# A change to a kernel

A Trainium2 kernel in Tile. Each change is traced through the code before it is run; then its result is given, and at the end why.

## The inputs

From the reference program:

~~~python
D_MODEL = 1024
BATCH = 1
SEQ = 512
DEPTH = 1
CHUNK = 64
QBLK = 128
A_QBLK = CHUNK
HEAD_DIM = 64
A_HEADS = 8
A_DIM = A_HEADS * HEAD_DIM
IDX_HEADS = 8
IDX_DIM = 64
TOPK_MAX = 256
B_HEADS = 8
B_DIM = B_HEADS * HEAD_DIM
C_HEADS = 4
C_HEAD_DIM = 128
C_DIM = C_HEADS * C_HEAD_DIM
N_MEM = 256
N_BRANCH = 3
D_FF = ((8 * D_MODEL // 3 + 255) // 256) * 256
REL_BUCKETS = 32
REL_MAX_DIST = 128
EPS = 1e-6
SPLIT_SIZES = (A_DIM, A_DIM, A_DIM, IDX_HEADS * IDX_DIM, IDX_DIM, IDX_HEADS,
               B_DIM, B_DIM, B_DIM, C_DIM, N_BRANCH * D_MODEL)
N_IN = sum(SPLIT_SIZES)
DEPTH_2 = 2
N_A = DEPTH_2 // 2
N_B = DEPTH_2 - N_A
PLE_DIM = 256
ROPE_THETA = 10000.0
A_HEADS_2 = 4
A_DQK = 128
A_DV = 256
A_QK = A_HEADS_2 * A_DQK
A_VW = A_HEADS_2 * A_DV
A_CONV = 4
A_CHUNK = 64
A_COLS = 2 * A_QK + 3 * A_VW + 2 * A_HEADS_2
B_KV_HEADS = 4
B_HD = 128
DILATED_GROUPS = ((128, 1), (512, 4), (2048, 16))
B_GROUPS = len(DILATED_GROUPS)
B_QW = B_GROUPS * B_KV_HEADS * B_HD
def setup_inputs(seed=0):
    out = dict(first_inputs(seed))
    for name, value in second_inputs(seed + 1).items():
        if name != "x":
            out[name + "_2"] = value
    return out
def setup_inputs(seed=0):
    import zlib
    import numpy as np
    out = dict(_drawn_inputs(seed))
    spreads = {}
    factors = {'b_gate': 8.0,
     'g_mem': 8.0,
     'g_mix_post': 3.319,
     'g_ffn_pre': 3.147,
     'g_ffn_post': 4.719,
     'hnorm_a_2': 3.598,
     'norm_kv_2': 8.0,
     'knorm_2': 8.0,
     'norm_b_2': 8.0,
     'qnorm_b_2': 8.0,
     'ple_norm_2': 7.307}
    for name, (base, spread) in spreads.items():
        noise = np.random.default_rng([zlib.crc32(name.encode()), seed]).standard_normal(out[name].shape)
        drawn = base * np.exp(spread * noise) if base else spread * noise
        out[name] = __import__('jax').numpy.asarray(drawn.astype(out[name].dtype))
    for name, factor in factors.items():
        out[name] = (out[name] * factor).astype(out[name].dtype)
    return out
~~~

## The kernel

This version passes the check below. Parts that the changes do not touch are left out, as marked.

~~~python
import math
from contextlib import ExitStack
import numpy as np
import concourse.bass as bass
import concourse.tile as tile
from concourse import mybir
from concourse import bass_isa
F32 = mybir.dt.float32
F32R = mybir.dt.float32r
BF = mybir.dt.bfloat16
AF = mybir.ActivationFunctionType
OP = mybir.AluOpType
PSUM = bass.MemoryType.PSUM
RMAX = bass_isa.ReduceOp.max
T = 512
# ... lines 16 to 28 left out
NV = _o
# ... lines 30 to 68 left out
class K:
    def __init__(s, ctx, tc, A, dbg=None):
        s.ctx, s.tc, s.nc, s.A = ctx, tc, tc.nc, A
        s.dbg = dbg
# ... lines 73 to 75 left out
        s.b4 = None
    def pool(s, name, bufs=1, space=None, ctx=None):
        kw = {"space": space} if space is not None else {}
        return (ctx or s.ctx).enter_context(s.tc.tile_pool(name=name, bufs=bufs, **kw))
# ... lines 80 to 92 left out
    def act(s, out, in_, func, **kw):
        i = s.nc.scalar.activation(out, in_, func, **kw)
        s.after(i, s.fence)
        s.since.append(i)
# ... lines 97 to 102 left out
    def pre(s, *spec):
        nc = s.nc
        u = len(s.order)
        s.order.append(spec)
        raw = s.wraw.tile([128, 1024], F32, name="wraw")
        for c in ((0, 512), (512, 1024)) if u == 0 else ((0, 1024),):
            nc.sync.dma_start(raw[:, c[0]:c[1]], s.A["W"][u][:, c[0]:c[1]])
        hi = s.whp.tile([128, 1024], F32R, name="wh")
        lo = s.wlp.tile([128, 1024], F32R, name="wl")
        if u == 0:
            for c in (slice(0, 512), slice(512, 1024)):
                s.split(hi[:, c], lo[:, c], raw[:, c])
            s.ready[spec] = hi, lo
            return
        if spec[0] in ("quad", "fmg"):
            n = 2 if spec[0] == "quad" else 8
            for i in range(n):
                c = slice(1024 // n * i, 1024 // n * (i + 1))
                s.split(hi[:, c], lo[:, c], raw[:, c], s.vec(spec[-1], spec[3] * n + i))
            s.ready[spec] = hi, lo
            return
        if s.hi_dve:
            nc.vector.tensor_copy(hi, raw)
        else:
            nc.scalar.activation(hi, raw, AF.Copy)
        s.share += s.dma_share
        if s.share >= 1.0:
            s.share -= 1.0
            nc.scalar.activation(lo, raw, AF.Copy, scale=-1.0)
            nc.gpsimd.dma_start(lo, s.A["W"][u], accum_op=OP.add)
        else:
            nc.vector.tensor_tensor(lo, raw, hi.bitcast(F32), op=OP.subtract)
        s.ready[spec] = hi, lo
# ... lines 136 to 141 left out
    def fm_g(s, spec, xs, evac, n=T, m=128, cut=3, view=False):
        u = s.w(*spec)
        ps = s.dps.tile([128, T], F32, name="dps")
        po = ps.rearrange("p (i c) -> p i c", i=4) if view else ps[:m, :n]
        for k in range(8):
            s.mm3(po, s.blk(u, k, m), (xs[0][:, k, :n], xs[1][:, k, :n]), k == 0, k == 7)
            if k == cut:
                yield
        evac(ps)
        yield
    def fm(s, *args, **kw):
        for _ in s.fm_g(*args, **kw):
            pass
    def fm4_g(s, wname, c0s, xs, evac, ks=range(8), mid=None, banks=None, view=False):
        with ExitStack() as c:
            if banks:
                pt = banks()
                pss = [pt[:, T * i:T * i + T] for i in range(4)]
            else:
                pp = s.b4 or s.pool("fm4", 4, PSUM, ctx=c)
                pss = [pp.tile([128, T], F32, name="b4") for _ in range(4)]
            g = mid() if mid else iter(())
            nk = len(ks)
            pos = [p.rearrange("p (i c) -> p i c", i=4) for p in pss] if view else pss
            for i, k in enumerate(ks):
                if i % 2 == 0:
                    u = s.w("fm4", wname, tuple(c0s), tuple(ks[i:i + 2]))
                for m in range(4):
                    s.mm3(pos[m], s.blk(u, 4 * (i % 2) + m), (xs[0][:, k], xs[1][:, k]), i == 0, i == nk - 1)
                if i >= 3:
                    next(g, None)
                yield
            s.drain(g)
            for m in range(4):
                evac(m, pss[m])
    def fm4(s, *args, **kw):
        s.drain(s.fm4_g(*args, **kw))
# ... lines 179 to 181 left out
        for n, _ in enumerate(g):
# ... lines 183 to 191 left out
    def drain(g):
        for _ in g:
            pass
    def split(s, hi, lo, src, scale=None):
        nc = s.nc
        if scale is None:
            nc.scalar.activation(hi, src, AF.Copy)
            nc.vector.tensor_tensor(lo, src, hi.bitcast(F32), op=OP.subtract)
        else:
            nc.scalar.activation(hi, src, AF.Copy, scale=scale)
            nc.vector.scalar_tensor_tensor(lo, src, scale, hi.bitcast(F32), op0=OP.mult, op1=OP.subtract)
    def vec(s, name, i=0):
        return s.vecs[:, VEC[name] + i:VEC[name] + i + 1]
    def cst(s, name):
        return s.csts[:, CST[name]:CST[name] + 128]
    def silu(s, z, ps, bc, gain=None):
        nc = s.nc
        nc.vector.tensor_tensor(z, ps, bc, op=OP.mult)
        e = s.tmp.tile([128, T], F32, name="t512")
        s.act(e, z, AF.Exp, scale=-1.0)
        s.act(e, e, AF.Ln, bias=1.0)
        s.act(e, e, AF.Exp, scale=-1.0)
# ... lines 214 to 217 left out
    def ssq(s, src, n=T, eng=None):
        nc = s.nc
        with ExitStack() as c:
            sqp = s.pool("sq", 2, ctx=c)
            acc = None
            for j in range(4):
                sq = sqp.tile([128, 2, T], F32, name="sq")[:, :, :n]
                nc.scalar.activation(sq, src[:, 2 * j:2 * j + 2, :n], AF.Square)
                if acc is None:
                    acc = sq
                else:
                    (eng or nc.vector).tensor_tensor(acc, acc, sq, op=OP.add)
            S = s.tmp.tile([128, T], F32, name="t512")[:, :n]
            nc.vector.tensor_tensor(S, acc[:, 0, :], acc[:, 1, :], op=OP.add)
        return S
    def ssq_add(s, S, src):
# ... lines 234 to 237 left out
        else:
            t = s.tmp.tile([128, T], F32, name="t512")
            nc.scalar.activation(t, src, AF.Square)
            nc.vector.tensor_tensor(S[0], S[0], t, op=OP.add)
    def colsum(s, hi, lo, pool=None):
        ps = pool.tile([128, T], F32, name="ops") if pool else s.aps.tile([128, T], F32, name="aps")
        s.mm(ps, s.onesr, hi, start=True)
        s.mm(ps, s.onesr, lo, stop=True)
        return ps
    def rstd_g(s, S, n, D, bcp=None, cols=True):
        nc = s.nc
        nt = n // 128
        ps = s.aps.tile([128, T], F32, name="aps")
        bc = (bcp or s.bcp).tile([128, T], F32, name="bc")
        if not cols:
            s.mm(ps[:, :n], s.cst("ones"), S, True, True)
            s.act(bc[:, :n], ps[:, :n], AF.Ln, scale=1.0 / D, bias=s.epsc)
            s.act(bc[:, :n], bc[:, :n], AF.Exp, scale=-0.5)
# ... lines 256 to 260 left out
        nc.vector.tensor_scalar(v[:, :nt], ps[:, :nt], 1.0 / D, EPS, op0=OP.mult, op1=OP.add)
# ... lines 262 to 270 left out
    def rstd_from(s, *args, **kw):
        g = s.rstd_g(*args, **kw)
        try:
            while True:
                next(g)
        except StopIteration as e:
            return e.value
    def xsplit(s, src, g, n=T, to=None, ks=range(8)):
        hi, lo = to or s.xs
        for k in ks:
            s.split(hi[:, k, :n], lo[:, k, :n], src[:, k, :n], s.vec(g, k))
        return hi, lo
    def run(s):
        s.setup()
# ... lines 285 to 294 stand in the diff
        s.const = s.pool("const")
        s.wraw = s.pool("wraw", 2)
        s.whp = s.pool("wh", 3)
        s.wlp = s.pool("wl", 3)
# ... lines 299 to 304 left out
        s.dps = s.pool("dps", 3, PSUM)
        s.aps = s.pool("aps", 1, PSUM)
        dr = s.pool("scratch", 1, bass.MemoryType.DRAM)
        s.pw = [dr.tile([128, 8, T], F32, name="pw%d" % l) for l in range(2)]
        s.xs = (xsp.tile([128, 8, T], F32R, name="xh"), xsp.tile([128, 8, T], F32R, name="xl"))
# ... lines 310 to 320 left out
    def warm(s, n):
# ... lines 322 to 324 left out
        ps = s.aps.tile([128, T], F32, name="aps")
        for _ in range(n):
            s.mm(ps, z[:, 0:128], z[:, 0:T], True, True)
    def mixers(s):
        nc, A = s.nc, s.A
        with ExitStack() as ph:
            s.gp = s.pool("gates", 1, ctx=ph)
            s.yp = s.pool("y", 1, ctx=ph)
            s.y32 = s.pool("y32", 1, ctx=ph)
            nc.sync.dma_start(s.vecs, A["vec"])
# ... lines 335 to 338 left out
            s.pre("fm4", "w_in", tuple(iq), (0, 1))
            for k in range(1, 8):
                nc.sync.dma_start(x[:, k, :], A["x"][:, k, :])
                if k == 3:
                    s.pre("fm4", "w_in", tuple(iq), (2, 3))
# ... lines 344 to 348 left out
            s.xsplit(x, "g_mix_pre")
            s.merged = s.h
            with ExitStack() as ia:
                s.idxp = s.pool("idx", 1, ctx=ia)
                with ExitStack() as sc:
# ... lines 354 to 369 left out
            S = [None]
# ... lines 371 to 375 left out
    def post_ev(s, r, S, m, ps, prev=None):
# ... lines 377 to 382 left out
    def post_norm(s, r, S, g, gn):
        nc = s.nc
        s.mark("postnorm")
        bc, _ = s.rstd_from(S[0], T, 1024, cols=False)
        s.S = [None]
# ... lines 388 to 403 left out
    def up(s, *args):
        s.drain(s.up_g(*args))
    def up_g(s, wname, yh, yl, G, first):
# ... lines 407 to 409 left out
        def prods(m, ks):
            if m // 2 not in us:
                us[m // 2] = s.w("rows", wname, m // 2)
            if m not in pss:
                pss[m] = s.dps.tile([128, T], F32, name="dps")
            for k in ks:
                s.mm3(pss[m], s.blk(us[m // 2], 4 * (m % 2) + k), (yh[:, k], yl[:, k]), k == 0, k == 3)
# ... lines 417 to 419 left out
        for j in range(4):
            for mm in range(2):
# ... lines 422 to 426 left out
                else:
                    t = s.tmp.tile([128, T], F32, name="t512")
                    nc.vector.tensor_tensor(t, ps, G[:, m], op=OP.mult)
                    nc.gpsimd.tensor_tensor(s.merged[:, m], s.merged[:, m], t, op=OP.add)
# ... lines 431 to 433 left out
    def tokmajor_g(s, xs, wspecs, evac, ntt=4):
        with ExitStack() as c:
            pp = s.b4 or s.pool("vps", ntt, PSUM, ctx=c)
            pss = [pp.tile([128, T], F32, name="b4") for _ in range(ntt)]
# ... lines 438 to 448 left out
    def stack(s, S, src):
        nc = s.nc
        for hh in range(2):
            r, o = slice(64 * hh, 64 * hh + 64), slice(64 - 64 * hh, 128 - 64 * hh)
            nc.scalar.activation(S[hh][r], src[r], AF.Copy)
            nc.vector.tensor_tensor(S[hh][o], src[r], S[hh][r].bitcast(F32), op=OP.subtract)
    def dup(s, DH, DL, src):
        nc = s.nc
        for hh in range(2):
            r, o = slice(64 * hh, 64 * hh + 64), slice(64 - 64 * hh, 128 - 64 * hh)
            nc.scalar.activation(DH[r, hh], src[r], AF.Copy)
            nc.vector.tensor_copy(DH[o, hh], DH[r, hh].bitcast(F32))
            nc.vector.tensor_tensor(DL[r], src[r], DH[r, hh].bitcast(F32), op=OP.subtract)
    def dsa_mem(s, x, iqc):
# ... lines 463 to 467 left out
        with ExitStack() as br:
            mp = s.pool("mem", 1, ctx=br)
            mk = [mp.tile([128, 4, 256], F32R, name="mk%d" % i) for i in range(2)]
            mv = [mp.tile([128, 2, T], F32R, name="mv%d" % i) for i in range(2)]
            cq = {h: [mp.tile([128, T], F32R, name="cq%d%d" % (h, i)) for i in range(2)] for h in range(2)}
            def scaled(d, ps, b, n=T):
                t = s.tmp.tile([128, T], F32, name="t512")[:, :n]
                nc.vector.tensor_tensor(t, ps[:, :n], b[:, :n], op=OP.mult)
                s.split(d[0], d[1], t)
            mstat = {}
            with ExitStack() as c:
                wk = s.pool("iw", 2, ctx=c)
                one = s.pool("iw1", 1, ctx=c)
                iqs = [one.tile([128, T], F32R, name="iqs%d" % h) for h in range(8)]
                def ev(m, ps):
                    q = wk.tile([128, T], F32, name="q")
# ... lines 484 to 507 stand in the diff
                mem = s.gp.tile([128, 8, T], F32, name="G")[:, :, :256]
                nc.sync.dma_start(mem, A["mem"])
                s.xsplit(mem, "g_mem", 256, to=(mh, ml))
                Sm = s.ssq(mem, 256)
                def cq_g(h):
                    return s.fm_g(("fm", "w_in", 3656 + 128 * h, 128), s.xs,
                                  lambda ps: scaled(cq[h], ps, s.bc))
                def mem_g():
                    s.mark("mem")
                    def ev(t, ps):
                        s.split(mv[0][:, t], mv[1][:, t], ps, mstat["c"][:, t:t + 1])
                    def mid():
# ... lines 520 to 522 left out
                    yield from s.with_mid(s.tokmajor_g((mh, ml), ("tm", "w_mem_kv", 512), ev, 2), mid)
                    for h in range(4):
                        yield from s.fm_g(("fm", "w_mem_kv", 128 * h, 128), (mh, ml),
                                          lambda ps: scaled([k[:, h] for k in mk], ps, mstat["b"], 256), 256)
                def score_g():
# ... lines 528 to 532 left out
                    for h in range(8):
                        for t in (3, 2, 1):
# ... lines 535 to 539 left out
                            r = wk.tile([128, T], F32, name="r")
# ... lines 541 to 544 left out
                            else:
                                nc.vector.scalar_tensor_tensor(s.score[t], r[:, :n], w, s.score[t],
                                                               op0=OP.mult, op1=OP.add)
                            if t < 3:
                                yield 1
                sps = s.pool("sps", 2, PSUM, ctx=c)
                fill = mem_g()
                for _ in range(4):
                    next(fill)
                s.weave(score_g(), fill)
                s.drain(fill)
                if s.dbg: s.dbg("score3", s.score[3])
            s.mark("mem")
            yh, yl = s.ynew()
            G = s.gp.tile([128, 8, T], F32, name="G")
            with ExitStack() as c:
                wk = s.pool("memw", 2, ctx=c)
# ... lines 562 to 564 left out
                zpp = s.pool("zps", 1, PSUM, ctx=c)
                ops = s.pool("ops", 2, PSUM, ctx=c)
                sc = 128 ** -0.5
                st = {}
# ... lines 569 to 596 left out
                    op = s.dps.tile([128, T], F32, name="dps")
# ... lines 598 to 619 left out
                s.drain(fill)
# ... lines 621 to 632 left out
    def transposed(s, a, pool):
        aT = pool.tile([128, 1280], F32R, name="aTh"), pool.tile([128, 1280], F32R, name="aTl")
        for lo, n, ii, pp in ((512, 512, (1, 3), s.dps), (1024, 256, (2,), s.dps), (0, 512, (0,), s.aps)):
            ps = pp.tile([128, T], F32, name=("aps" if pp is s.aps else "dps"))
# ... lines 637 to 641 left out
            s.split(aT[0][:, lo:lo + n], aT[1][:, lo:lo + n], ps[:, :n])
        return aT
    def stick_branch(s, br):
# ... lines 645 to 647 left out
        vp = s.pool("bv", 1, ctx=br)
        v = vp.tile([128, 4, 8, 128], F32R, name="v")
        keep = vp.tile([128, 1280], BF, name="keep")
# ... lines 651 to 653 left out
        def ev(t, ps):
            p = ps.rearrange("p (h d) -> p h d", h=8)
            s.split(v[:, t, :, 0:64], v[:, t, :, 64:128], p, s.cols[:, t:t + 1])
        s.drain(s.tokmajor_g(s.xs, ("tm", "w_in", 3144), ev))
        s.gates_sigmoid(2, s.GC)
        pr = s.prp
        wk = s.pool("bw", 3, ctx=br)
        w1 = s.pool("bw1", 1, ctx=br)
        zpp = s.pool("zps", 1, PSUM, ctx=br)
        ops = s.pool("ops", 1, PSUM, ctx=br)
        pairs, st, ys = {}, {}, {}
        def proj(j):
# ... lines 666 to 677 left out
            yield from s.fm_g(("fm", "w_in", 2120 + 128 * j, 128), s.xs, evq)
            yield from s.fm_g(("fm", "w_in", 2632 + 128 * j, 128), s.xs, evk)
        def logits(h):
# ... lines 681 to 688 left out
                s.mm(o[:, n - 128:], s.sticknegb, s.identb)
            r = slice(64 * hh, 64 * hh + 64)
            for t in range(4):
                n = 128 * (t + 1)
# ... lines 693 to 705 stand in the diff
            j, hh = divmod(h, 2)
            a = st.pop(h)
            o = ops.tile([128, T], F32, name="o")
            for i in range(4):
                for p in range(2):
                    s.mm(o[:, 128 * i:], v[:, i, h], a[p][:, TOFF[i]:TOFF[i] + TW[i]], i + p == 0, i + p == 4)
            if hh == 0:
                ys[j] = s.y32.tile([128, T], F32, name="y32")
            r = slice(64 * hh, 64 * hh + 64)
            t = s.tmp.tile([128, T], F32, name="t512")
            nc.scalar.activation(t[0:64], o[64:128], AF.Copy)
            nc.vector.tensor_tensor(ys[j][r], o[0:64], t[0:64], op=OP.add)
            if hh:
                if s.dbg: s.dbg("attB%d" % j, ys[j])
                s.split(s.yB[0][:, j], s.yB[1][:, j], ys[j])
# ... lines 721 to 735 left out
        def fill():
            for j in range(1, 4):
# ... lines 738 to 742 left out
                if j == 2:
                    for _ in range(2):
                        yield next(g)
            yield from g
            yield from s.dsa_proj(0)
        s.drain(proj(0))
        u = s.up_g("w_up_c", s.yC[0], s.yC[1], s.GC, True)
        for _ in range(3):
            next(u)
# ... lines 752 to 754 left out
        s.drain(f)
# ... lines 756 to 771 left out
    def dsa_branch(s, br):
# ... lines 773 to 775 left out
        vp = s.pool("av", 1, ctx=br)
        v = vp.tile([128, 4, 8, 128], F32R, name="v")
        def ev(t, ps):
            s.split(v[:, t, :, 0:64], v[:, t, :, 64:128], ps.rearrange("p (h d) -> p h d", h=8), s.cols[:, t:t + 1])
        s.drain(s.tokmajor_g(s.xs, ("tm", "w_in", 1024), ev))
        s.gates_sigmoid(1, s.GB)
        wk = s.pool("aw", 2, ctx=br)
# ... lines 783 to 785 left out
        st, ys = {}, {}
# ... lines 787 to 816 left out
        def values(h):
# ... lines 818 to 823 left out
            if hh == 0:
                ys[j] = s.y32.tile([128, T], F32, name="y32")
# ... lines 826 to 836 left out
        def main():
# ... lines 838 to 847 left out
            s.drain(f)
# ... lines 849 to 853 left out
        def fill():
            yield from s.dsa_proj(1)
            yield from u
            st["y"], st["G"] = s.ynew(), s.gp.tile([128, 8, T], F32, name="G")
# ... lines 858 to 864 left out
        for _ in range(3):
# ... lines 866 to 869 left out
        s.drain(f)
        s.drain(ua[0])
        s.dma_share = 0.0
    def ffn(s):
        nc = s.nc
        s.mark("ffn")
        xs = s.xs
        with ExitStack() as ph:
            fp = s.pool("f", 1, ctx=ph)
            rp = s.pool("fr", 1, ctx=ph)
            wk = s.pool("fw", 2, ctx=ph)
            st = {}
            def mid():
# ... lines 883 to 885 left out
                st["bc"] = (yield from s.rstd_g(s.S[0], T, 1024, cols=False))[0]
                s.table(SILU)
            r = rp.tile([128, 8, T], F32, name="r")
            S = [None]
            def gate(pg):
                g = wk.tile([128, T], F32, name="g")
                nc.vector.tensor_tensor(g, pg, st["bc"], op=OP.mult)
                s.act(g, g, AF.Silu)
                nc.gpsimd.tensor_tensor(g, g, st["bc"], op=OP.mult)
                return g
            for half in range(2):
                fh = fp.tile([128, 11, T], F32R, name="fh")
                fl = fp.tile([128, 11, T], F32R, name="fl")
                def act(i, g, pu):
                    f = wk.tile([128, T], F32, name="f")
                    nc.vector.tensor_tensor(f, pu, g, op=OP.mult)
                    s.split(fh[:, i], fl[:, i], f)
                i0 = 0
                gs = {}
                if half == 0:
                    def ev(m, ps):
                        if m < 2:
                            gs[m] = gate(ps)
                        else:
                            act(m - 2, gs[m - 2], ps)
                    s.fm4("w_ffn_in", [0, 128, 2816, 2944], xs, ev, mid=mid)
                    i0 = 2
                for i in range(i0, 11):
# ... lines 914 to 916 left out
                    s.fm(("fm", "w_ffn_in", 128 * m, 128), xs, evg)
                    s.fm(("fm", "w_ffn_in", 2816 + 128 * m, 128), xs, lambda ps: act(i, gs[i], ps))
                u = None
                for m in range(8):
                    ps = s.dps.tile([128, T], F32, name="dps")
# ... lines 922 to 926 left out
                    if half == 0:
                        nc.scalar.activation(r[:, m], ps, AF.Copy)
                    else:
                        s.post_ev(r, S, m, ps, r[:, m])
# ... lines 931 to 941 stand in the diff
                for _ in range(4):
                    yield
# ... lines 944 to 951 stand in the diff
            with ExitStack() as c3:
                cp = s.pool("cb", 2, ctx=c3)
                cb = [cp.tile([128, T + 4], F32, name="cb") for _ in range(2)]
                for i in range(2):
                    nc.gpsimd.memset(cb[i][:, 0:4], 0.0)
                def conv(m, ps):
                    c = cb[m % 2]
                    nc.vector.tensor_tensor(c[:, 4:], ps, st["bc"], op=OP.mult)
                    nc.scalar.activation(qk[:, m], c[:, 1:1 + T], AF.Copy, scale=s.vec("conv", m))
                    for t in range(1, 4):
                        nc.vector.scalar_tensor_tensor(qk[:, m], c[:, 1 + t:1 + t + T], s.vec("conv", 8 * t + m),
                                                       qk[:, m], op0=OP.mult, op1=OP.add)
                s.dma_share = 1.0
                first = s.fm4_g("w_in_a_2", [128 * m for m in range(4)], xs, conv, mid=mid)
                for _ in range(8):
                    next(first)
                gp = s.pool("mg", 1, ctx=c3)
                ig, fg, e, one4, b, u = [gp.tile([4, T], F32, name="g%d" % i) for i in range(6)]
                def ev(ps):
                    nc.vector.tensor_tensor(ig, ps[0:4], bc[0:4], op=OP.mult)
                    nc.vector.tensor_scalar(ig, ig, s.vec("b_i")[0:4], None, op0=OP.add)
                    nc.vector.tensor_tensor(fg, ps[32:36], bc[32:36], op=OP.mult)
                    nc.vector.tensor_scalar(fg, fg, s.vec("b_f")[0:4], None, op0=OP.add)
                    nc.scalar.activation(e, fg, AF.Abs)
                    s.act(e, e, AF.Exp, scale=-1.0)
                    s.act(e, e, AF.Ln, bias=1.0)
                    nc.vector.scalar_tensor_tensor(fg, fg, 0.0, e, op0=OP.min, op1=OP.subtract)
                    nc.gpsimd.memset(one4, 1.0)
                    nc.vector.tensor_tensor_scan(b, one4, fg, 0.0, op0=OP.mult, op1=OP.add)
                    nc.vector.tensor_tensor(u, ig, b, op=OP.subtract)
                    nc.vector.tensor_tensor_scan(nM, u, u, 0.0, op0=OP.max, op1=OP.max)
                    nc.vector.tensor_tensor(en, b, nM, op=OP.add)
                    s.act(en, en, AF.Exp, scale=-1.0)
                    nc.vector.tensor_scalar(nM, nM, -1.0, None, op0=OP.mult)
                second = s.fm_g(("mg",), xs, ev, m=64)
                next(second)
                s.drain(first)
                bc, cols = st["bc"], st["cols"]
                s.drain(second)
                for m in range(4, 8):
                    s.fm(("fm2", "w_in_a_2", 128 * m, 128), xs, lambda ps: conv(m, ps))
# ... lines 993 to 1000 left out
            o = qp.tile([128, 8, T], F32, name="o")
            zx = qp.tile([128, T], F32, name="z")
            z = [qk[:, 0], qk[:, 4], zx, qk[:, 1], qk[:, 5], qk[:, 2], qk[:, 6], qk[:, 3]]
            def o_g(ms):
                for m in ms:
                    s.fm(("fm2", "w_in_a_2", 2048 + 128 * m, 128), xs,
                         lambda ps: nc.vector.tensor_tensor(o[:, m], ps, bc, op=OP.mult))
            for g in range(2):
                s.drain(s.tokmajor_g(xs, ("tm2", "w_in_a_2", 1024 + 512 * g), lambda t, ps: s.split(
                    v[:, t, 512 * g:512 * g + 512], vl[:, t, 512 * g:512 * g + 512], ps, cols[:, t:t + 1])))
# ... lines 1011 to 1013 left out
                s.act(o[:, m], o[:, m], AF.Sigmoid)
            s.table(EXPLN)
            with ExitStack() as c2:
                wk = s.pool("mw", 1, ctx=c2)
# ... lines 1018 to 1041 stand in the diff
                    zt = zpp.tile([128, 4 * T], F32, name="z")
                    for i in (0, 1, 3, 2):
                        s.mm(zt[:, TOFF[i]:TOFF[i] + TW[i]], qk[:, 4 + h, 128 * i:128 * i + 128], qk[:, h, 128 * i:],
                             start=i != 3, stop=True)
                    nc.vector.scalar_tensor_tensor(E, zt[:, :1280], 128 ** -0.5, E, op0=OP.mult, op1=OP.mult)
                    Eh, El = wk.tile([128, 1280], F32R, name="Eh"), wk.tile([128, 1280], F32R, name="El")
                    s.split(Eh, El, E)
                    hs[h] = Eh, El, eb
                def values(h):
                    Eh, El, eb = hs[h]
                    sls = [slice(TOFF[i], TOFF[i] + TW[i]) for i in range(4)]
                    dn = s.aps.tile([128, T], F32, name="aps")
                    for p, E in enumerate((Eh, El)):
                        for i in range(4):
                            s.mm(dn[:, 128 * i:], s.onesr, E[:, sls[i]], start=p + i == 0, stop=p + i == 4)
# ... lines 1057 to 1059 left out
                    for k in range(2):
                        nm = s.dps.tile([128, T], F32, name="dps")
                        c = 256 * h + 128 * k
                        for i in range(4):
                            s.mm3(nm[:, 128 * i:], (v[:, i, c:c + 128], vl[:, i, c:c + 128]),
                                  (Eh[:, sls[i]], El[:, sls[i]]), i == 0, i == 3)
                        nc.vector.tensor_tensor(o[:, 2 * h + k], nm, o[:, 2 * h + k], op=OP.mult)
                        sq.append(s.tmp.tile([128, T], F32, name="t512"))
                        nc.scalar.activation(sq[k], o[:, 2 * h + k], AF.Square)
                    nc.vector.tensor_tensor(sq[0], sq[0], sq[1], op=OP.add)
                    nc.vector.tensor_tensor(d, d, eb, op=OP.max)
                    nc.scalar.activation(d, d, AF.Square, scale=EPS ** 0.5)
                    nc.vector.tensor_scalar(eb, d, 1e30, 1e-36, op0=OP.min, op1=OP.max)
                    hs[h] = sq[0], eb
                def norm(h):
                    sq, d = hs.pop(h)
                    S = s.aps.tile([128, T], F32, name="aps")
                    s.mm(S, s.cst("ones"), sq, True, True)
                    for m in (2 * h, 2 * h + 1):
                        nc.gpsimd.tensor_tensor(o[:, m], o[:, m], z[m], op=OP.mult)
                    nc.vector.scalar_tensor_tensor(d, S, 1.0 / 256, d, op0=OP.mult, op1=OP.add)
                    s.act(d, d, AF.Ln)
                    s.act(d, d, AF.Exp, scale=-0.5)
                    for m in (2 * h, 2 * h + 1):
# ... lines 1084 to 1102 stand in the diff
                    norm(3)
                    s.drain(out)
                ys = [View(lambda k, t=t: t[:, :, 128 * k:128 * k + 128]) for t in (v, vl)]
                def ev(m, ps):
                    nc.vector.tensor_tensor(s.h[:, m], ps, s.h[:, m], op=OP.add)
                    s.ssq_add(s.S, s.h[:, m])
                def fill():
                    for m in range(8):
                        yield from s.fm_g(("fm2", "w_in_a_2", 3072 + 128 * m, 128), xs,
                                          lambda ps: s.silu(z[m], ps, bc, s.vec("hnorm", m)))
# ... lines 1113 to 1127 stand in the diff
            pl_ = pp.tile([128, 2, T], F32R, name="pl")
            s.split(ph_, pl_, praw)
            for g in range(2):
# ... lines 1131 to 1137 stand in the diff
                    nc.scalar.activation(t, ps, AF.Copy)
# ... lines 1139 to 1158 stand in the diff
                yield
                st["bc"] = (yield from s.rstd_g(s.S[0], T, 1024, cols=False))[0]
                s.S = [None]
                s.table(SIGM)
            def ev(m, ps, c=slice(0, T)):
                g = wk.tile([128, T], F32, name="g")[:, c]
                nc.vector.tensor_tensor(g, ps[:, c], st["bc"][:, c], op=OP.mult)
                s.act(g, g, AF.Sigmoid)
                nc.vector.tensor_tensor(g, g, pw[:, m, c], op=OP.mult)
                nc.vector.tensor_tensor(s.h[:, m, c], s.h[:, m, c], g, op=OP.add)
                if l == 0:
                    s.split(s.xs[0][:, m], s.xs[1][:, m], s.h[:, m])
                    s.ssq_add(s.S, s.h[:, m])
                else:
                    nc.sync.dma_start(A["out"][:, m, c], s.h[:, m, c])
            s.fm4("w_ple_gate_2", [(l, 128 * m) for m in range(4)], xs, ev, ks=ks, mid=mid)
            for m in range(4, 7 if l else 8):
                s.fm(("pleg", l, m), xs, lambda ps: ev(m, ps))
            if l == 0:
                s.table(EXPLN)
            else:
                u = s.w("pleg", l, 7)
                ps = [s.dps.tile([128, T], F32, name="dps") for _ in range(2)]
                for i, c in enumerate((slice(0, 256), slice(256, T))):
                    for k in range(8):
# ... lines 1184 to 1190 stand in the diff
        s.dma_share = 0.0
        with ExitStack() as ph:
            kp = s.pool("dk", 1, ctx=ph)
            late = kp.tile([128, 1536], F32, name="late")
# ... lines 1195 to 1201 left out
            vq = kp.tile([128, 4, T], F32, name="vq")
            zsb = kp.tile([128, 4, T], F32, name="zs")
            y32 = kT
            wk = s.pool("dw", 1, ctx=ph)
# ... lines 1206 to 1212 stand in the diff
                nc.vector.tensor_tensor(
                    t.rearrange("p (w c f) -> p w c f", w=2, c=4), cs.rearrange("p (w c f) -> p w c f", w=2, c=4),
                    rg[:, 256 * i:256 * i + 256].rearrange("p (w f) -> p w f", w=2).unsqueeze(2).to_broadcast([128, 2, 4, 128]),
                    op=OP.mult)
# ... lines 1217 to 1219 left out
            def rstd_g():
                S = s.S[0]
# ... lines 1222 to 1227 left out
                nc.scalar.activation(m, ps[:, :8], AF.Copy)
                s.act(cols, m, AF.Ln, scale=1.0 / 1024, bias=s.epsc)
                s.act(cols, cols, AF.Exp, scale=-0.5)
# ... lines 1231 to 1238 left out
            def quad(wname, c0s, gain, hooks, classes=True):
                pss = [s.b4.tile([128, T], F32, name="b4") for _ in range(4)]
                for k in range(8):
                    if k % 2 == 0:
                        u = s.w("quad", wname, tuple(c0s), k // 2, gain)
# ... lines 1244 to 1250 left out
            def rope(pss, tab):
                ss = w2.tile([128, 4, 4], F32, name="rss")
                X = []
                for c in range(4):
                    x = xp.tile([128, 4, 128], F32, name="rx")
                    nc.scalar.activation(x, pss[c].rearrange("p (j f) -> p j f", j=4), AF.Copy)
                    X.append(x)
                for c in range(4):
                    x = X[c]
                    for j in range(4):
                        sq = w2.tile([128, 128], F32, name="rsq")
# ... lines 1262 to 1284 left out
                ps = s.dps.tile([128, T], F32, name="dps")
# ... lines 1286 to 1308 left out
            def z_tile(m):
                u = s.w("fmg", "w_in_b_2", 1536 + 128 * m, 0, "norm_b")
                ps = s.dps.tile([128, T], F32, name="dps")
                for k in range(8):
                    s.mm3(ps, s.blk(u, k), (xs[0][:, k], xs[1][:, k]), k == 0, k == 7)
                s.silu(zsb[:, m], ps, bc)
            sc = 128 ** -0.5
            hs = {}
            def logits(h):
                q1, q23 = qt[h]
                l = w2.tile([128, 4 * T], F32, name="l")
                zb = [s.b4.tile([128, T], F32, name="b4") for _ in range(4)]
# ... lines 1321 to 1329 left out
                def masked(o, z, d, n, m):
                    nc.vector.scalar_tensor_tensor(
                        l[:, o:o + n * m].rearrange("p (i c) -> p i c", i=n), z[:, :n * m].rearrange("p (i c) -> p i c", i=n),
                        sc, d[:, :m].unsqueeze(1).to_broadcast([128, n, m]), op0=OP.mult, op1=OP.add)
# ... lines 1334 to 1338 left out
                mx = wk.tile([128, T], F32, name="mx")
# ... lines 1340 to 1343 left out
                mb = wk.tile([128, T], F32, name="mb")
                nc.gpsimd.partition_all_reduce(mb, mx, 128, RMAX)
                b4 = mb.rearrange("p (i c) -> p i c", i=4)
                bp = mb.rearrange("p (a c) -> p c a", c=4)
                nc.vector.tensor_tensor(lw[:, :, :128], lw[:, :, :128], b4, op=OP.subtract)
                nc.vector.tensor_tensor(lw[:, :3, 128:], lw[:, :3, 128:], b4[:, 1:], op=OP.subtract)
                for g in range(2):
                    nc.vector.tensor_tensor(lc[:, :, g], lc[:, :, g], bp, op=OP.subtract)
                s.act(l[:, :896], l[:, :896], AF.Exp)
                s.act(l[:, 1024:], l[:, 1024:], AF.Exp)
                a23 = wk.tile([128, T], F32, name="a23")
                nc.vector.tensor_tensor(a23.rearrange("p (c a) -> p c a", c=4), lc[:, :, 0], lc[:, :, 1], op=OP.add)
                ws = wk.tile([128, T], F32, name="ws")
                w4 = ws.rearrange("p (i c) -> p i c", i=4)
                nc.vector.tensor_tensor(ws.rearrange("p (i b c) -> p i b c", i=4, c=4), a23.rearrange("p (c i b) -> p i b c", c=4, i=4),
                                        lw[:, :, :128].rearrange("p i (b c) -> p i b c", c=4), op=OP.add)
                nc.vector.tensor_tensor(w4[:, 1:], w4[:, 1:], lw[:, :3, 128:], op=OP.add)
                hs[h] = l, a23, ws
            def values(h):
                a, a23, ws = hs.pop(h)
                ot = s.dps.tile([128, T], F32, name="dps")
# ... lines 1365 to 1368 left out
                oc = s.dps.tile([128, T], F32, name="dps")
# ... lines 1370 to 1374 left out
                nc.scalar.activation(t.rearrange("p (a c) -> p c a", c=4),
                                     oc.rearrange("p (c a) -> p c a", c=4), AF.Copy)
                nc.vector.tensor_tensor(t, ot, t, op=OP.add)
                rd = s.tmp.tile([128, T], F32, name="t512")
                s.act(rd, dn, AF.Ln)
                s.act(rd, rd, AF.Exp, scale=-1.0)
                nc.vector.tensor_tensor(y32[:, h], t, rd, op=OP.mult)
# ... lines 1382 to 1389 stand in the diff
                if m // 2 not in us:
                    us[m // 2] = s.w("rows2", "w_out_b_2", m // 2)
                if m not in pss:
                    pss[m] = s.dps.tile([128, T], F32, name="dps") if m < 7 else s.aps.tile([128, T], F32, name="aps")
                for k in ks:
                    s.mm3(pss[m], s.blk(us[m // 2], 4 * (m % 2) + k), (xs[0][:, k], xs[1][:, k]), k == 0, k == 3)
            r = rstd_g()
            pk = quad("w_kv_2", [128 * h for h in range(4)], "norm_kv", {2: [lambda: next(r)], 4: [lambda: next(r)]})
# ... lines 1398 to 1401 left out
            z_tile(0)
            X2 = qquad(2, {5: [lambda: queries(X1, QS[1], (0, 1))], 6: [lambda: queries(X1, QS[1], (2, 3))]})
            logits(1)
            z_tile(1)
            pv = quad("w_kv_2", [512 + 128 * h for h in range(4)], "norm_kv", {5: [lambda: queries(X2, QS[2], (0, 1))], 6: [lambda: queries(X2, QS[2], (2, 3))]}, False)
            for t in range(4):
                nc.scalar.activation(v[:, t], pv[t], AF.Copy, scale=cols[:, t:t + 1])
                for c in range(4):
                    nc.sync.dma_start(vq[32 * t:32 * t + 32, c, :], v[c:128:4, t, :])
# ... lines 1411 to 1440 stand in the diff
    if kind in ("fm", "fm2", "pleg", "fmg"):
        if kind == "pleg":
            w, c0, m = inp["w_ple_gate_2"][spec[1]], 128 * spec[2], 128
        else:
# ... lines 1445 to 1451 left out
    elif kind == "quad":
        w, cs, kk = inp[spec[1]], spec[2], spec[3]
        w = w[0] if w.ndim == 3 else w
        for i, c0 in enumerate(cs):
# ... lines 1456 to 1465 left out
    elif kind == "fm4":
        w, cs, ks = inp[spec[1]], spec[2], spec[3]
        w = w[0] if w.ndim == 3 and spec[1] != "w_ple_gate_2" else w
        for m, c0 in enumerate(cs):
            wm = w[c0[0]][:, c0[1]:c0[1] + 128] if isinstance(c0, tuple) else w[:, c0:c0 + 128]
            for k2, k in enumerate(ks):
# ... lines 1472 to 1483 left out
def host_arrays(inp, order):
    def cols(v, n):
        return np.asarray(v, np.float32).reshape(n, 128).T
    vec = np.zeros((128, NV), np.float32)
    def put(name, a):
        vec[:a.shape[0], VEC[name]:VEC[name] + a.shape[1]] = a
# ... lines 1490 to 1517 left out
def emit(tc, A, dbg=None):
# ... lines 1519 to 1537 left out
~~~

## The check

Each version is built for the chip and then run in the instruction-level simulator with its race detector on. The run must end, and the outputs must be finite and agree with the reference within bounds. A version can fail by a data race, a semaphore race, a deadlock, NaN or inf, wrong values, a read of memory that it has not written, or a refusal by the build. The simulator fills memory that was never written with NaN and refuses most reads of bytes that still belong to an earlier tile. Tile gives a tile its slot at its first write; tiles of one tag take their slots in the order in which the code first writes them, while other ready work may be reordered; a deadlock over slots is found when the kernel is built.

## Change 1, to the kernel above

~~~diff
--- before.py
+++ after.py
@@ -285,10 +285,10 @@
         s.table(EXPLN)
         s.mixers()
         s.ffn()
-        s.mlstm()
-        s.ple(0)
-        s.dilated()
-        s.ple(1)
+        for l, stage in enumerate((s.mlstm, s.dilated)):
+            with ExitStack() as ctx:
+                s.ple(l, stage(ctx))
+        s.b4 = None
     def setup(s):
         nc, A = s.nc, s.A
         s.ctx.enter_context(s.tc.manual_schedule(engines={mybir.EngineType.PE}))
@@ -484,24 +484,28 @@
                     nc.vector.tensor_tensor(q, ps, s.bc, op=OP.mult)
                     s.stack(iqs[2 * m:2 * m + 2], q)
                 def mid():
-                    yield
-                    S = s.ssq(x, eng=nc.gpsimd)
-                    yield
-                    yield
+                    S = s.ssq(x)
+                    for _ in range(4):
+                        yield
                     s.bc, s.cols = yield from s.rstd_g(S, T, 1024)
-                s.fm4("w_in", iqc, s.xs, ev, mid=mid)
+                first = s.fm4_g("w_in", iqc, s.xs, ev, mid=mid)
+                for _ in range(8):
+                    next(first)
                 s.dma_share = 0.5
                 ikh = one.tile([128, T], F32R, name="ikh")
                 ikl = one.tile([128, T], F32R, name="ikl")
                 iw = one.tile([128, 32], F32, name="iw")
                 iwT = one.tile([8, T], F32, name="iwT")
-                def ev(ps):
+                def ev2(ps):
                     k32 = wk.tile([128, T], F32, name="q")
                     nc.vector.tensor_tensor(k32[0:64], ps[0:64], s.bc[0:64], op=OP.mult)
                     nc.vector.tensor_tensor(k32[64:128], ps[0:64], s.bc[0:64], op=OP.mult)
                     s.split(ikh, ikl, k32)
                     nc.vector.scalar_tensor_tensor(iwT, ps[64:72], 8 ** -0.5, s.bc[64:72], op0=OP.mult, op1=OP.mult)
-                s.fm(("fm", "w_in", 2048, 72), s.xs, ev, m=72)
+                second = s.fm_g(("fm", "w_in", 2048, 72), s.xs, ev2, m=72)
+                next(second)
+                s.drain(first)
+                s.drain(second)
                 mh, ml = s.ynew()
                 mh = mh.rearrange("p a (b n) -> p (a b) n", b=2)
                 ml = ml.rearrange("p a (b n) -> p (a b) n", b=2)
@@ -693,13 +697,15 @@
                 s.mm(zt[:, QOFF[t]:QOFF[t] + n], QS[hh][r, 128 * t:128 * t + 128], KL[r, :n], stop=True)
             e = wk.tile([128, 1280], F32, name="e")
             nc.scalar.activation(e, z, AF.Abs)
+            c = wk.tile([128, 1280], F32, name="e")
+            nc.scalar.activation(c, z, AF.Copy)
             s.act(e, e, AF.Exp, scale=-1.0)
             s.act(e, e, AF.Ln, bias=1.0)
-            nc.vector.scalar_tensor_tensor(e, z, 0.0, e, op0=OP.max, op1=OP.add)
+            nc.vector.scalar_tensor_tensor(e, c, 0.0, e, op0=OP.max, op1=OP.add)
             nc.vector.tensor_tensor_scan(e[:, ::-1], keep, e[:, ::-1], 0.0, op0=OP.mult, op1=OP.add)
-            nc.vector.tensor_tensor(e, z, e, op=OP.subtract)
-            s.act(e, e, AF.Exp)
-            st[h] = e
+            nc.vector.tensor_tensor(c, c, e, op=OP.subtract)
+            s.act(c, c, AF.Exp)
+            st[h] = c
         def transp(h):
             st[h] = s.transposed(st[h], w1)
         def values(h):
@@ -931,11 +937,12 @@
             s.table(EXPLN)
             s.ple_proj(1, lambda: s.post_norm(r, S, "g_ffn_post", "norm_a"))
         if s.dbg: s.dbg("x2", s.h)
-    def mlstm(s):
+    def mlstm(s, ctx):
         nc, A = s.nc, s.A
         s.mark("mlstm")
         xs = s.xs
         with ExitStack() as ph:
+            vp = s.pool("mv", 1, ctx=ctx)
             qp = s.pool("mq", 1, ctx=ph)
             st = {}
             def mid():
@@ -944,8 +951,8 @@
                 st["bc"], st["cols"] = yield from s.rstd_g(s.S[0], T, 1024)
                 s.S = [None]
             qk = qp.tile([128, 8, T], F32, name="qk")
-            v = qp.tile([128, 4, 1024], F32R, name="v")
-            vl = qp.tile([128, 4, 1024], F32R, name="vl")
+            v = vp.tile([128, 4, 1024], F32R, name="v")
+            vl = vp.tile([128, 4, 1024], F32R, name="vl")
             nM = qp.tile([4, T], F32, name="M4")
             en = qp.tile([4, T], F32, name="en4")
             uc = qp.tile([128, 16], F32, name="uc")
@@ -1018,24 +1025,27 @@
                 w2 = s.pool("mw2", 2, ctx=c2)
                 zpp = s.pool("zps", 1, PSUM, ctx=c2)
                 dec, hs = {}, {}
-                def decay(h):
+                def decay_rows(h):
                     Mb = w2.tile([128, T], F32, name="Mb")
                     row = wk.tile([1, T], F32, name="row")
                     nc.sync.dma_start(row, nM[h:h + 1])
                     nc.gpsimd.partition_broadcast(Mb, row)
-                    E = w2.tile([128, 1280], F32, name="E")
                     dg = wk.tile([128, 4, 128], F32, name="dg")
                     nc.gpsimd.tensor_tensor(dg, Mb.rearrange("p (i c) -> p i c", i=4),
                                             s.cst("causneg").unsqueeze(1).to_broadcast([128, 4, 128]), op=OP.add)
+                    row = wk.tile([1, T], F32, name="row")
+                    nc.sync.dma_start(row, en[h:h + 1])
+                    eb = w2.tile([128, T], F32, name="eb")
+                    nc.gpsimd.partition_broadcast(eb, row)
+                    dec[h] = Mb, dg, eb
+                def decay(h):
+                    Mb, dg, eb = dec[h]
+                    E = w2.tile([128, 1280], F32, name="E")
                     for i in range(4):
                         uci = uc[:, 4 * i + h:4 * i + h + 1]
                         s.act(E[:, TOFF[i]:TOFF[i] + 128], dg[:, i], AF.Exp, bias=uci)
                         if i < 3:
                             s.act(E[:, TOFF[i] + 128:TOFF[i] + TW[i]], Mb[:, 128 * i + 128:], AF.Exp, bias=uci)
-                    row = wk.tile([1, T], F32, name="row")
-                    nc.sync.dma_start(row, en[h:h + 1])
-                    eb = w2.tile([128, T], F32, name="eb")
-                    nc.gpsimd.partition_broadcast(eb, row)
                     dec[h] = E, eb
                 def weights(h):
                     E, eb = dec.pop(h)
@@ -1084,19 +1094,23 @@
                         nc.vector.tensor_tensor(o[:, m], o[:, m], d, op=OP.mult)
                         s.split(ys[0][:, m], ys[1][:, m], o[:, m].rearrange("p (i c) -> p i c", i=4))
                 def main():
-                    decay(0)
-                    weights(0)
-                    decay(1)
+                    for h in range(2):
+                        decay_rows(h)
+                        decay(h)
+                        if h == 0:
+                            weights(0)
                     yield 4
                     for h in range(3):
                         values(h)
                         yield 1
                         weights(h + 1)
                         if h < 2:
+                            decay_rows(h + 2)
+                        yield 1
+                        norm(h)
+                        if h < 2:
                             decay(h + 2)
                         yield 2
-                        norm(h)
-                        yield 1
                     values(3)
                     for _ in range(3):
                         next(out)
@@ -1113,15 +1127,23 @@
                 out = s.fm4_g("w_out_a_2", [128 * m for m in range(4)], ys, ev, view=True,
                               banks=lambda: zpp.tile([128, 4 * T], F32, name="z"))
                 s.weave(main(), fill())
+        def rest(split):
+            for m in range(4):
+                split(m)
             for m in range(4, 8):
-                s.fm(("fm2", "w_out_a_2", 128 * m, 128), ys, lambda ps: ev(m, ps), view=True)
-        if s.dbg: s.dbg("h1", s.h)
+                def evs(ps):
+                    ev(m, ps)
+                    split(m)
+                s.fm(("fm2", "w_out_a_2", 128 * m, 128), ys, evs, view=True)
+            if s.dbg: s.dbg("h1", s.h)
+        return rest
     def ple_proj(s, l, between):
         nc, A = s.nc, s.A
         s.mark("plep")
         with ExitStack() as ph:
             pp = s.pool("plep", 1, ctx=ph)
             wk = s.pool("pleo", 2, ctx=ph)
+            more = s.pool("pj", 4, PSUM, ctx=ph)
             praw = pp.tile([128, 2, T], F32, name="praw")
             nc.sync.dma_start(praw, A["p"][l])
             ph_ = pp.tile([128, 2, T], F32R, name="ph")
@@ -1131,7 +1153,7 @@
                 u = s.w("plew", l, g)
                 for mm in range(4):
                     m = 4 * g + mm
-                    ps = s.dps.tile([128, T], F32, name="dps")
+                    ps = more.tile([128, T], F32, name="pj") if 2 <= m < 6 else s.dps.tile([128, T], F32, name="dps")
                     for k in range(2):
                         s.mm3(ps, s.blk(u, 2 * mm + k), (ph_[:, k], pl_[:, k]), k == 0, k == 1)
                     t = wk.tile([128, T], F32, name="pwo")
@@ -1139,20 +1161,17 @@
                     nc.sync.dma_start(s.pw[l][:, m], t)
                     if m == 1:
                         between()
-    def ple(s, l):
+    def ple(s, l, rest):
         nc, A = s.nc, s.A
         s.mark("ple%d" % l)
         with ExitStack() as ph:
             pp = s.pool("ple", 1, ctx=ph)
             wk = s.pool("plew", 3, ctx=ph)
-            xh = pp.tile([128, 8, T], F32R, name="xh")
+            xs = (pp.tile([128, 8, T], F32R, name="xh"), pp.tile([128, 8, T], F32R, name="xl"))
             pw = pp.tile([128, 8, T], F32, name="pw")
-            if l == 0:
-                pp.tile([128, 8, T], F32, name="gap")
-            xs = xh, pp.tile([128, 8, T], F32R, name="xl")
             nc.sync.dma_start(pw, s.pw[l])
             ks = range(8)
-            s.xsplit(s.h, "ple_norm%d" % l, to=xs, ks=ks)
+            rest(lambda m: s.split(xs[0][:, m], xs[1][:, m], s.h[:, m], s.vec("ple_norm%d" % l, m)))
             st = {}
             def mid():
                 yield
@@ -1184,7 +1203,7 @@
                         s.mm3(ps[i][:, c], s.blk(u, k), (xs[0][:, k, c], xs[1][:, k, c]), k == 0, k == 7)
                     ev(7, ps[i], c)
         if s.dbg: s.dbg("h%d" % (2 + 2 * l), s.h)
-    def dilated(s):
+    def dilated(s, ctx):
         nc, A = s.nc, s.A
         s.mark("dil")
         xs = s.xs
@@ -1206,7 +1225,7 @@
             w2 = s.pool("dw2", 2, ctx=ph)
             q3 = s.pool("dq", 3, ctx=ph)
             xp = s.pool("dx", 5, ctx=ph)
-            s.b4 = s.pool("b4", 4, PSUM, ctx=ph)
+            s.b4 = s.pool("b4", 4, PSUM, ctx=ctx)
             rg = s.tmp.tile([128, T], F32, name="t512")
             nc.sync.dma_start(rg, A["rg"])
             for i, t in ((0, ck), (1, cs)):
@@ -1382,8 +1401,10 @@
             def finish(h):
                 nc.vector.tensor_tensor(y32[:, h], y32[:, h], zsb[:, h], op=OP.mult)
                 s.split(xs[0][:, h], xs[1][:, h], y32[:, h])
+            hook = []
             def ev(m, ps):
                 nc.vector.tensor_tensor(s.h[:, m], ps, s.h[:, m], op=OP.add)
+                hook[0](m)
                 s.ssq_add(s.S, s.h[:, m])
             us, pss = {}, {}
             def prods(m, ks):
@@ -1411,30 +1432,33 @@
             logits(2)
             z_tile(2)
             values(0)
+            z_tile(3)
             logits(3)
+            finish(0)
             values(1)
-            z_tile(3)
-            for h in range(2):
-                finish(h)
+            finish(1)
             out = s.fm4_g("w_out_b_2", [128 * m for m in range(4)], xs, ev, ks=range(4))
             next(out)
+            prods(4, (0,))
             next(out)
-            prods(4, range(2))
+            prods(4, (1,))
             values(2)
+            finish(2)
             values(3)
-            finish(2)
             finish(3)
             next(out)
             prods(4, (2,))
             for m in (5, 6, 7):
                 prods(m, range(3))
+        def rest(split):
+            hook.append(split)
             s.drain(out)
+            s.pre("fm4", "w_ple_gate_2", tuple((1, 128 * m) for m in range(4)), (0, 1))
             for m in (4, 5, 6, 7):
                 prods(m, (3,))
                 ev(m, pss[m])
-            s.b4 = None
-            s.dma_share = 1.0
-        if s.dbg: s.dbg("h3", s.h)
+            if s.dbg: s.dbg("h3", s.h)
+        return rest
 def unit_array(inp, spec):
     kind = spec[0]
     out = np.zeros((128, 1024), np.float32)
~~~

### Trace

1. Hunks in order.
 - `run`: a loop over `mlstm`/`ple(0)` and `dilated`/`ple(1)`, each pair in its own `ctx`; `s.b4 = None` afterwards.
 - `dsa_mem`: `ssq` on VectorE, the fm4 generator paused after 8 trips, the 72-column product started before its evacuation.
 - Stick `logits`: z copied into a second tile of tag `e`.
 - `mlstm`: `v`/`vl` move to pool `mv` in `ctx`; `decay` is divided; `norm(h)` moves before `decay(h+2)`; the tail becomes `rest`.
 - `ple_proj`: PSUM pool `pj`, 4 banks.
 - `ple`: `gap` removed, `rest` called with a split hook.
 - `dilated`: `b4` in `ctx`, `finish` calls moved, a `pre`, and the tail in `rest`.

2. Pool lifetime, l=0. `vp` is opened in `ctx` before `qp` in `ph`, so `ph` closes first. `rest` multiplies by `ys`, views of `v` and `vl`, still alive. `ev` was bound twice in `mlstm`; the last binding is `ev(m, ps)`, which is what `rest` calls. `ple`'s tiles now stand beside `mv`: 32 KiB for `mv`, 48 for the three tiles, 6 for `g`. That is less than `mlstm` held itself (v, vl, qk and o alone are 64, and `mw`/`mw2` about 32 more). No space question.

3. Pool lifetime, l=1. `b4` is a PSUM pool in `ctx`, opened after SBUF pools of `ph` that close before it. Is closing out of order refused? The passing code opens `fm4` (PSUM), then `mg` (SBUF), then closes `fm4` first in `s.drain(first)`, so an order across the two memories is not enforced. `ple(1)` calls `s.fm4`, where `pp = s.b4 or ...` takes the live pool: 4 + 3 `dps` + 1 `aps` = 8 banks. `s.b4 = None` comes after both stages, and l=0 still meets None.

4. `dsa_mem`. fm4 yields at i=0..7, calling `next(g)` from i=3. i=3 runs `ssq` to its first yield, i=4,5,6 use yields two to four, i=7 enters `rstd_g`. Then `next(second)` issues k=0..3 into a `dps` bank. `s.drain(first)` finishes `mid`, assigning `s.bc`, before `evac(m, ...)`; `ev2` runs last and reads the same `s.bc`. fm4's 4 banks plus 4 make 8, and `sps` opens only after `first` has closed its pool. `S` is written before `rstd_g` reads it.

5. Stick logits: values. `c = copy(z)`; `e = max(c,0) + log(1+exp(-|z|))`; scan; `c = c - e`; exp; `st[h] = c`. The arithmetic is the old one, with both SBUF inputs starting at partition 0. ACT reading PSUM z and writing SBUF F32 is legal.

6. Stick logits: slots. Tag `e` has `bufs=3`, and each head now takes two. Can this lock? `e` dies at the subtract; `c` lives until `transp(h)`. One head ahead: c0, e1, c1 fill three, and e1 is freed without any later instruction. Two ahead: c0, c1, e2 fill three, and c2 waits for `transp(0)`. The logits(2) matmuls that precede it on the manually ordered TensorE need only z(1) released, by reads that need no slot. So `transp(0)` still issues and c0 is freed. Three ahead would lock: z(3) would wait for c2's copy. The loop that orders `logits` and `transp` is left out; it must be no deeper than two. This stays a residual doubt.

7. `mlstm` main loop. h=0: rows(0), decay(0), weights(0) pops `dec[0]`; rows(1), decay(1). `dg` has one slot: dg(1) follows decay(0)'s reads. Trip 0: values(0), weights(1), rows(2), norm(0), decay(2). eb has two slots; eb(2) is first written while eb(0) is still needed as `d` in norm(0). Does a ring form? eb(2) waits for norm(0), and norm(0)'s inputs are `sq`, `d`, `o`, `z`, `S`, none from rows(2). The GpSimd products of norm(0) stand later in code but are ready work that may be placed first, since only TensorE is scheduled manually. The old `decay(2)` likewise created eb(2) before norm(0). Mb(2) takes Mb(0)'s slot, E(2) that of E(0). `row` has one slot, alternately filled and broadcast; no row needs a later one.
 Trip 1: weights(2) pops what decay(2) set; rows(3), norm(1), decay(3). Trip 2: weights(3), no rows, norm(2).

8. Weave positions, with the yield counts taken as fill steps (the body of `weave` is left out). `fill` takes two steps per m, so z[m] exists after 2(m+1). norm(0) now comes at 4+1+1=6 and needs 4; norm(1) at 10 needs 8; norm(2) at 14 needs 12; norm(3) after 16 needs 16. The aliases: z[3]=qk1 is written at step 8, weights(1) stands at 5; z[5]=qk2 at step 12, weights(2) at 9; z[7]=qk3 at 16, weights(3) at 13. Overwriting v columns 256h.. in norm(h) follows values(h).

9. `ple_proj`. `pj` takes four banks beside `dps` 3 and `aps` 1: exactly 8. In `ffn` the only pools in `ph` are SBUF, and `fm4` has closed. m=2..5 use the four `pj` tiles once each. The call for l=0 is in left-out lines; the `ia` stack with its branch pools is closed before the mixers tail.

10. `ple`. `xs` channels are each written by the hook: l=0 m=0..3 directly, 4..7 in `evs`; l=1 m=0..3 in `ev` through `hook[0]`, 4..7 by `ev(m, pss[m])`. All eight are written before `fm4` reads k=0..7. The hook reads `s.h[:, m]` after its update. `s.S` is complete before `mid` takes `rstd_g`. `gap` was never written.

11. `dilated` order. `finish(0)` overwrites `xs[:,0]`, which `z_tile` reads for every k. `z_tile(3)` now stands before `logits(3)` and before `finish(0)`, and the quads are earlier, so the old contents are no longer wanted. `prods(4,(0,))` follows `finish(0)`, `prods(4,(1,))` follows `finish(1)`; k=2 and 3 follow both later finishes. `out` i=2 also comes after `finish(2)`. `hook` is filled before `s.drain(out)`, and evacuation happens only there, since just three trips ran earlier.

12. Weight slots there. `wh` has 3: A (out 0,1), C (rows 2), B (out 2,3), D (rows 3, into A's slot after i=1). In `rest` the drain ends B; the `pre` then takes a fourth reuse. Even if it had to wait for C, the k=3 products need only `xs`, the weight units C and D, already in their slots, and already owned banks (dps for 4,5,6, aps for 7), so TensorE does not wait on it. Its spec `(1, 128*m)` tuple with `(0, 1)` equals what `fm4_g` asks of `s.w`. Dropping `dma_share = 1.0` only selects the VectorE subtraction.

13. Weighing. No ordering or value fault was found in printed lines. The riskiest new access is the write of `c` in the three-slot tag `e`; it is closed by `z` being read only by ACT's Abs and Copy, so TensorE reaches `transp`, subject to the unseen loop depth. A smaller doubt is the `pj` bank count at the unseen first call. The forecast is a pass.

Verdict before the run: it passes the check (chance of passing: 82 in 100).

### Result

The version passed the check. It also gave the right result on a Trainium2 chip.

## Why change 1 passed

A near version was refused by the build:

~~~text
ValueError: Not enough space for pool "fm4" with 8 kb per partition, max_allocated=0 in MemoryType.PSUM. There was 0 banks left
  Pool allocated at kernel.py:79
  line 1557, in kernel: order = emit(tc, A)
  line 1543, in emit: with ExitStack() as ctx:
~~~

From that version to this one:

~~~diff
--- before.py
+++ after.py
@@ -289,4 +289,5 @@
             with ExitStack() as ctx:
                 s.ple(l, stage(ctx))
+        s.b4 = None
     def setup(s):
         nc, A = s.nc, s.A
@@ -1457,5 +1458,4 @@
                 prods(m, (3,))
                 ev(m, pss[m])
-            s.b4 = None
             if s.dbg: s.dbg("h3", s.h)
         return rest
~~~

The version holds because `ple(1)` borrows PSUM that is already open. `b4` now lives in `ctx`, which `run` keeps open through `s.ple(l, stage(ctx))`. PSUM has 8 banks per partition (the Trainium skill, PSUM page). `dps` takes 3, `aps` 1 and `b4` 4, so none is free when `ple(1)` reaches `s.fm4("w_ple_gate_2", ...)`. There, `pp = s.b4 or s.pool("fm4", 4, PSUM, ctx=c)` opens a new pool only if `s.b4` is None.

The near version cleared `s.b4` at the end of `dilated`'s `rest`. `ple` calls `rest` before that `s.fm4`, and clearing the attribute does not close the pool. The code then asked for four more banks, 8 KiB, and the message says so: pool "fm4", "8 kb per partition", "0 banks left". The message names the pool but not the caller; the two versions first differ at the end of that `rest`, and the only later printed request for "fm4" is the one in `ple(1)`.

This version clears the name in `run` after both stages, so the live pool is reused. The earlier kernel also cleared it in `dilated`, but there `b4` was opened with `ctx=ph` and closed with that block, so `fm4` found four free banks.

The rule comes from code, skill page and message together.

The trace in hindsight. Step 3 decided it: it found the live pool, counted 4 + 3 + 1 = 8 and placed the clearing after both stages. Step 13 named tag `e` as riskiest instead, although the bank reuse left no margin.

Step 12 is false at "takes a fourth reuse": with three slots and the printed order A, C, B, D, the `pre` is the fifth unit and the second reuse. Its conclusion does not need that count.

Step 6 is false at "by reads that need no slot": the Abs and the Copy that read z(1) write `e` and `c` of tag `e`, and each takes a slot. With c0 they fill exactly the three slots, so its conclusion for two heads ahead stands.

The result settles the slot doubt of step 6, whose ordering loop is left out, and step 9's doubt about `pj` at the unseen first call. Step 8 rested on the left-out body of `weave`.

To carry over. When a PSUM pool's lifetime is moved to an outer stack, check that the attribute through which later code reuses it stays set until the pool closes, and add up the banks at the next pool request.
